# A change to a kernel

A Trainium2 kernel in Tile for eight cores. Each change is traced through the code before it is run; then its result is given, and at the end why.

## The inputs

From the reference program:

~~~python
D_MODEL = 1024
BATCH = 1
SEQ = 2048
DEPTH = 2
CHUNK = 64
N_EVEN = (DEPTH + 1) // 2
N_ODD = DEPTH // 2
A_WIDTH = D_MODEL // 2
A_HEAD_DIM = 128
A_HEADS = A_WIDTH // A_HEAD_DIM
A_SUB = 8
A_NSUB = CHUNK // A_SUB
B_WIDTH = D_MODEL // 2
B_HEAD_DIM = 64
B_HEADS = B_WIDTH // B_HEAD_DIM
B_DECAY_LORA = 64
B_ICL_LORA = 64
B_VRES_LORA = 32
C_WIDTH = D_MODEL
C_BLOCKS = 4
C_BLOCK_DIM = C_WIDTH // C_BLOCKS
C_CONV = 4
C_POW = 8.0
EVEN_SPLITS = (A_WIDTH, 2 * A_WIDTH, 3 * A_WIDTH, 4 * A_WIDTH, 4 * A_WIDTH + B_WIDTH, 4 * A_WIDTH + 2 * B_WIDTH, 4 * A_WIDTH + 3 * B_WIDTH, 4 * A_WIDTH + 4 * B_WIDTH)
EVEN_COLS = 4 * A_WIDTH + 5 * B_WIDTH
ODD_COLS = 2 * C_WIDTH
DEEPNORM_ALPHA = (2.0 * DEPTH) ** 0.25
DEEPNORM_BETA = (8.0 * DEPTH) ** -0.25
LN_EPS = 1e-5
RMS_EPS = 1e-6
B_GN_EPS = B_HEAD_DIM * 1e-5
kernel_name = 'hybrid_hgrn2_rwkv7_rglru_deepnorm_encoder'
_first_inputs = setup_float32
_narrow_inputs = setup_float32
~~~

## The kernel

This version passes the check below. Parts that the changes do not touch are left out, as marked.

~~~python
import ml_dtypes
import numpy as np
import concourse.bass as bass
from concourse import mybir
from concourse.libnrt import PhysicalAddress, get_dma_mask_from_physical
from concourse.replica_groups import logical_to_physical_core_id
ACT = mybir.ActivationFunctionType
ALU = mybir.AluOpType
AX = mybir.AxisListType
BF = mybir.dt.bfloat16
F32 = mybir.dt.float32
U16 = mybir.dt.uint16
GROUPS = [list(range(8))]
SQRT2 = 2.0 ** 0.5
EXPM05 = float(np.exp(-0.5))
LEVELS_A = (1, 2, 4, 8, 16)
LEVELS_B = (1, 2, 4, 8, 16, 32, 64)
def input_shard_spec():
    ax = ("core_a", "core_b", "hbm")
    r = {"ada_w": (None, None, ax), "ada_b": (None, ax), "b_rk": (None, ax, None), "b_w2": (None, None, ax), "b_a2": (None, None, ax)}
    for nm in ("b_w0", "b_a0", "b_kk", "b_ka", "b_gn_g", "b_gn_b"):
        r[nm] = (None, ax)
    return r
def _constants():
# ... lines 25 to 28 left out
    incl = (p <= f).astype(np.float32)
# ... lines 30 to 44 left out
    cf = np.concatenate([eye, np.tile((np.arange(8) % 2)[None, :], (128, 1))], 1).astype(np.float32)
    return c16.astype(ml_dtypes.bfloat16), cu, cf
def kernel(tc, ins, outs):
    nc = tc.nc
    V, S, G, T = nc.vector, nc.scalar, nc.gpsimd, nc.tensor
# ... lines 50 to 52 left out
    c16n, cun, cfn = _constants()
    def tt(out, a, b, op=ALU.mult, e=None):
        (e or V).tensor_tensor(out=out, in0=a, in1=b, op=op)
    def ts(out, a, s1, s2=None, op0=ALU.mult, op1=ALU.add, e=None):
        if s2 is None:
            (e or V).tensor_scalar(out=out, in0=a, scalar1=s1, scalar2=None, op0=op0)
        else:
            (e or V).tensor_scalar(out=out, in0=a, scalar1=s1, scalar2=s2, op0=op0, op1=op1)
    def stt(out, a, s, b, op0=ALU.mult, op1=ALU.add):
        V.scalar_tensor_tensor(out=out, in0=a, scalar=s, in1=b, op0=op0, op1=op1)
    def act(out, a, f, bias=None, scale=None):
        kw = {}
        if bias is not None:
            kw["bias"] = bias
        if scale is not None:
            kw["scale"] = scale
        S.activation(out=out, in_=a, func=f, **kw)
    from contextlib import ExitStack
    with ExitStack() as es:
        sp = es.enter_context(tc.sbuf_pool(name="sp", bufs=1))
        CLS = [(2064, 13), (4224, 10), (8192, 4), (16384, 4)]
        CLSA = [(2048, 8), (4608, 2)]
        SHARED = ("GT", "hp", "wl", "gAt0", "gAt1", "yc", "yn", "CAH", "cxa", "tr", "sin")
        class Pool:
            def __init__(self, cls, pre):
                self.cls, self.pre = cls, pre
            def tile(self, shape, dt, name=None, tag=None):
                n = 4 if dt == F32 else 2
                for d in shape[1:]:
                    n *= d
                if name in SHARED:
                    flat = sp.tile([128, 512], BF, name=name, tag="c1024", bufs=6)
                    v = flat[0:shape[0], 0:n // 2]
                    v = v.bitcast(dt) if dt != BF else v
                    nm = "abcdef"[:len(shape) - 1]
                    return v.rearrange("p (" + " ".join(nm) + ") -> p " + " ".join(nm), **{a: d for a, d in zip(nm, shape[1:])}) if len(shape) > 2 else v
                if n <= 1024:
                    return sp.tile(list(shape), dt, name=name, **({"tag": tag} if tag else {}))
                for sz, bufs in self.cls:
                    if n <= sz:
                        flat = sp.tile([128, sz // 2], BF, name=name, tag=f"{self.pre}{sz}", bufs=bufs)
                        v = flat[0:shape[0], 0:n // 2]
                        if dt != BF:
                            v = v.bitcast(dt)
                        if len(shape) > 2:
                            nm = "abcdef"[:len(shape) - 1]
                            v = v.rearrange("p (" + " ".join(nm) + ") -> p " + " ".join(nm), **{a: d for a, d in zip(nm, shape[1:])})
                        return v
                raise ValueError((name, n))
        cp = sb = Pool(CLS, "c")
        ap_ = Pool(CLSA, "a")
        pz = es.enter_context(tc.psum_pool(name="pz", bufs=6))
        pa = es.enter_context(tc.psum_pool(name="pa", bufs=2))
        def sml(dt=F32, shape=(128, 512)):
            return pz.tile(list(shape), dt, name="sml", tag="sml")
        def smlA(dt=F32, shape=(128, 512)):
            return pa.tile(list(shape), dt, name="smlA", tag="smlA")
        def big(shape=(128, 512), f=None):
            return [(f or sml)(shape=shape) for _ in range(2)]
        def sa_(shape, dt=BF, name="t"):
            return ap_.tile(list(shape), dt, name=name)
        def st(shape, dt=BF, name="t"):
            return sb.tile(list(shape), dt, name=name)
        ld_ = nc.sync.dma_start
        la_ = nc.scalar.dma_start
        cT = cp.tile([128, 8], BF, name="cT")
        SM1 = cp.tile([14, 128], BF, name="SM1")
        cI = cp.tile([128, 128], BF, name="cI")
        ada = cp.tile([128, 2, 8, 384], BF, name="ada")
        xo = cp.tile([128, 2, 1024], BF, name="xo")
        VR = cp.tile([8, 2, 64], BF, name="VR")
# ... lines 124 to 133 left out
        wB = cp.tile([128, 8, 4, 64], BF, name="wB")
        wl = cp.tile([128, 4, 2, 64], BF, name="wl")
        wz = cp.tile([128, 8, 512], BF, name="wz")
        lo2 = cp.tile([128, 64], BF, name="lo2")
        c16 = cp.tile([128, c16n.shape[1] - 128], BF, name="c16")
        cf = cp.tile([128, cfn.shape[1]], F32, name="cf")
        cu = cp.tile([128, cun.shape[1]], U16, name="cu")
# ... lines 141 to 150 left out
        def loads_after_mod0(mo):
            V.tensor_copy(out=wB[0:1, 0, 0, 0:1], in_=mo[0:1, 0:1])
            with tc.manual_schedule(engines={mybir.EngineType.SP}):
                for q in range(4):
                    ld_(out=wB[:, :, q, :], in_=evB[q][:, :, bass.ds(pid * 64, 64)])
        ident = cI[:]
# ... lines 157 to 160 left out
        mA = [cu[:, 32 * i:32 * i + 32] for i in range(6)]
        mB = [cu[:, 192 + 128 * i:192 + 128 * i + 128] for i in range(7)]
        identf = cf[:, 0:128]
        epsc = cp.tile([128, 3], F32, name="epsc")
# ... lines 165 to 167 left out
        def sqrt_warm(after):
            w = cp.tile([1, 2], F32, name="warm")
            ts(w[:, 0:1], after, 0.0, 1.0)
            act(w[:, 1:2], w[:, 0:1], ACT.Sqrt)
        psm = sml(BF, (128, 16))
        T.transpose(psm[:, 0:14], SM1[:], ident[0:14, 0:14])
        sm1 = cp.tile([128, 14], BF, name="sm1")
        V.tensor_copy(out=sm1[:], in_=psm[:, 0:14])
        adab = sm1[:, 0:6].rearrange("p (l g) -> p l g", l=2)
        muz = sm1[:, 6:14].rearrange("p (q m) -> p q m", q=2)
        cth = cp.tile([128, 8], F32, name="cth")
        cond = cp.tile([128, 8], BF, name="cond")
# ... lines 180 to 184 left out
        def mod_send(l):
# ... lines 186 to 189 left out
            mo = cp.tile([128, 4], F32, name=f"mo{l}")
# ... lines 191 to 194 left out
            me = cp.tile([128, 8, 4], F32, name=f"me{l}")
# ... lines 196 to 200 left out
        def mod_recv(l):
            md = cp.tile([128, 24], F32, name=f"md{l}")
            V.tensor_copy(out=md[:].rearrange("p (r i) -> p r i", i=3), in_=mes[l][:, :, 0:3])
            ts(md[:, 8:24], md[:, 8:24], 1.0, op0=ALU.add)
            mods[l] = md
            return md
        mod_send(0)
        md = mod_recv(0)
        hTo = cp.tile([128, 8, 2, 128], BF, name="hTo")
# ... lines 210 to 221 left out
        HH = [cp.tile([128, 2, 8, 2, 2, 128], BF, name=f"H{q}") for q in range(2)]
        H = [HH[q // 2][:, q % 2] for q in range(4)]
        hall = cp.tile([128, 8, 2, 2, 128], BF, name="hall")
        hp = st([128, 2, 2, 128], name="hp")
        wA = cp.tile([128, 8, 4, 128], BF, name="wA")
        gnb = cp.tile([128, 2, 64], BF, name="gnb")
        ang = cp.tile([128, 128], BF, name="ang")
        SM2 = cp.tile([80, 128], BF, name="SM2")
        wo = [None, None]
        lnr = cp.tile([128, 2, 2, 1024], BF, name="lnr")
        V.tensor_copy(out=lo2[0:1, 0:1], in_=hTo[0:1, 7, 0, 0:1])
        with tc.manual_schedule(engines={mybir.EngineType.SP}):
            ld_(out=lo2[0:64, :], in_=ins["b_w2"][0])
            ld_(out=lo2[64:128, :], in_=ins["b_a2"][0])
            ld_(out=c16[:], in_=nc.inline_tensor(np.ascontiguousarray(c16n[:, 128:]), name="c16d")[:])
        PEQ = {mybir.EngineType.PE}
        ORD = tc.manual_schedule(engines={mybir.EngineType.PE, mybir.EngineType.Activation, mybir.EngineType.DVE})
        rst = cp.tile([128, 8, 128], BF, name="rst")
        G.memset(rst[:], 1.0)
        G.memset(rst[:, :, 0:1], 0.0)
        U = [st([128, 1032], name=f"U{q}") for q in range(3)]
        for q in range(3):
            G.memset(U[q][0:64, 0:1], 0.0)
        ORD.__enter__()
        with tc.collective(replica_groups=GROUPS, shared_outs=[h[:] for h in H] + [hall[:]], sems=5) as cc:
            incs = []
            for q in range(4):
                incs.append(cc.remote_dma_broadcast_einops(
                    H[q][:].rearrange("p r k c t -> p r (k c t)"), hTo[:, 2 * q:2 * q + 2].rearrange("p k c t -> p (k c t)"),
                    remote_sem=cc.sems[q], repeat="R p f -> S p R f"))
            wl1 = cp.tile([128, 2, 4, 2, 64], BF, name="wl1")
# ... lines 253 to 280 left out
        vf = cp.tile([128, 8], F32, name="vf")
        V.tensor_copy(out=vf[:], in_=psv[:])
        V.tensor_copy(out=wA[0:1, 0, 0, 0:1], in_=hp[0:1, 0, 0, 0:1])
        with tc.manual_schedule(engines={mybir.EngineType.SP}):
# ... lines 285 to 295 left out
            for i, nm in enumerate(("b_gn_g", "b_gn_b")):
                ld_(out=gnb[:, i, :], in_=ins[nm][0].unsqueeze(0).broadcast_to([128, 64]))
            ld_(out=ang[:], in_=ins["a_norm_g"][0][bass.ds(head * 128, 128)].unsqueeze(0).broadcast_to([128, 128]))
            for l in range(2):
                for i, nm in enumerate(("ln_g", "ln_b")):
                    ld_(out=lnr[:, l, i, :], in_=ins[nm][l].unsqueeze(0).broadcast_to([128, 1024]))
        om = cp.tile([128, 3], F32, name="om")
        ts(om[:], vf[:, 0:3], -1.0, 1.0)
        nkk = cp.tile([128, 1], F32, name="nkk")
        ts(nkk[:], vf[:, 5:6], -1.0)
        half = cp.tile([128, 4], F32, name="half")
        ts(half[:, 0:2], vf[:, 3:5], 0.5)
        ts(half[:, 2:3], vf[:, 6:7], 0.5)
        ts(half[:, 3:4], vf[:, 6:7], -0.5, 1.0)
        P = [[[sml() for n in range(2)] for c in range(2)], [[(sml, smlA)[c]() for n in range(2)] for c in range(2)]]
        def bpass(pr_, ks):
            for k in ks:
                for c in range(2):
                    for n in range(2):
                        T.matmul(P[pr_][c][n][:], lhsT=wB[:, k, 2 * pr_:2 * pr_ + 2, :].rearrange("p q n -> p (q n)"),
                                 rhs=H[k // 2][:, 4 * n:4 * n + 4, k % 2, c, :], start=(k == 0), stop=(k == 7))
        bpass(0, range(8))
        bpass(1, range(6))
        graw = st([128, 1024], name="graw")
        def evac(q, c, n, e):
            pr_, lo = {1: (0, 0), 2: (0, 64), 0: (1, 0), 3: (1, 64)}[q]
            src = P[pr_][c][n][lo:lo + 64, :]
            dst = graw[64 * c:64 * c + 64, 512 * n:512 * n + 512] if q == 3 else U[q][64 * c:64 * c + 64, 1 + 512 * n:513 + 512 * n]
            if e is S:
                act(dst, src, ACT.Copy)
            else:
                e.tensor_copy(out=dst, in_=src)
        def halo_(q):
            V.tensor_copy(out=U[q][64:128, 0:1], in_=U[q][0:64, 1024:1025])
        for n in range(2):
# ... lines 331 to 339 left out
        for c in range(2):
# ... lines 341 to 346 left out
            act(hidf[0:64, 1024 * c:1024 * c + 1024], hidf[0:64, 1024 * c:1024 * c + 1024], ACT.Tanh)
        halo_(1)
        rkv = [st([128, 1024], name=f"lp{q}") for q in range(3)]
        def lerp(q):
            tmp = st([128, 1024], name="lerp_t")
            ts(tmp[:], U[q][:, 0:1024], vf[:, q:q + 1])
            stt(rkv[q][:], U[q][:, 1:1025], om[:, q:q + 1], tmp[:])
        rB, kB, vB = rkv
        lerp(1)
        kkn = st([128, 1024], name="kkn")
        ts(kkn[:], kB[:], nkk[:])
        k2 = st([128, 1024], name="k2")
        tt(k2[:], kkn[:], kkn[:])
        tha = st([128, 1024], F32, name="tha")
        ld = st([128, 1024], F32, name="ld")
        for q, (dst, hc) in enumerate(((ld, 0), (tha, 1))):
            pl = big()
            for n in range(2):
# ... lines 365 to 367 left out
            for n in range(2):
                act(dst[:, 512 * n:512 * n + 512], pl[n][:], ACT.Tanh, scale=0.5, bias=half[:, hc:hc + 1])
        bpass(1, (6, 7))
        pn = big()
# ... lines 372 to 376 left out
        qh = sa_([128, 8, 128], name="qh")
        q0 = sa_([128, 8, 128], name="q0")
        khA = sa_([128, 8, 128], name="khA")
        fA = sa_([128, 1024], F32, name="fA")
        q0f = q0[:].rearrange("p r t -> p (r t)")
        khf = khA[:].rearrange("p r t -> p (r t)")
        qhf = qh[:].rearrange("p r t -> p (r t)")
        def qf_mm(qi):
            pps = []
            for n in range(2):
                pp = sml()
                for k in range(8):
                    T.matmul(pp[:], lhsT=wA[:, k, qi, :], rhs=H[k // 2][:, 4 * n:4 * n + 4, k % 2, bass.ds(par, 1), :].rearrange("p r c t -> p r (c t)"),
                             start=(k == 0), stop=(k == 7))
                pps.append(pp)
            return pps
        pq_ = qf_mm(0)
        ts(ld[:], ld[:], -0.5 * EXPM05, -0.5 * EXPM05)
        Bc = st([128, 8, 128], F32, name="Bc")
        Bcf = Bc[:].rearrange("p j t -> p (j t)")
        V.tensor_tensor_scan(out=Bcf, data0=rst[:].rearrange("p j t -> p (j t)"), data1=ld[:], initial=0.0, op0=ALU.mult, op1=ALU.add)
        cm = cp.tile([128, 8], F32, name="cm")
        V.tensor_copy(out=cm[:], in_=Bc[:, :, 63])
        gs_ = cp.tile([128, 8], F32, name="gs_")
        tt(Bc[:], Bc[:], cm[:].unsqueeze(2).broadcast_to([128, 8, 128]), ALU.subtract)
        S.preload_act_table_set("natural_log_exp_and_others")
        act(rs[:], rs[:], ACT.Ln)
        rsb = st([128, 1024], name="rsb")
        act(rsb[:], rs[:], ACT.Exp, scale=-0.5)
        E1 = st([128, 1024], name="E1")
        E2 = st([128, 1024], name="E2")
        ecn = cp.tile([128, 8], F32, name="ecn")
        ec0 = cp.tile([128, 1], F32, name="ec0")
        act(ecn[:], cm[:], ACT.Exp, scale=-1.0)
        act(E1[:], Bcf, ACT.Exp)
        act(E2[:], Bcf, ACT.Exp, scale=-1.0)
        halo_(2)
        lerp(2)
        for n in range(2):
            evac(0, 0, n, V)
        for n in range(2):
            act(q0f[:, 512 * n:512 * n + 512], pq_[n][:], ACT.Copy)
        pf_ = qf_mm(1)
        for n in range(2):
            evac(0, 1, n, S)
        for c in range(2):
            for n in range(2):
                evac(3, c, n, S)
        iA = sa_([128, 8, 128], name="iA")
        gA = sa_([128, 8, 128], name="gA")
        def ig_mm(rh):
            pi = sml(shape=(128, 2, 2, 128))
            for r in range(2):
                for k in range(8):
                    T.matmul(pi[:, r].rearrange("p q n -> p (q n)"), lhsT=H[k // 2][:, 2 * rh + r, k % 2, bass.ds(par, 1), :].rearrange("p c t -> p (c t)"),
                             rhs=wA[:, k, 2:4, :].rearrange("p q n -> p (q n)"), start=(k == 0), stop=(k == 7))
            rl = slice(2 * rh, 2 * rh + 2)
            act(iA[:, rl], pi[:, :, 0, :], ACT.Copy)
            act(gA[:, rl], pi[:, :, 1, :], ACT.Copy)
        nicl = st([128, 1024], name="nicl")
        ts(nicl[:], tha[:], -0.5, -0.5)
        AR = st([128, 8, 2, 128], name="AR")
        Bt = st([128, 8, 128], name="Bt")
        Kt = st([128, 8, 128], name="Kt")
        def jt(t):
            return t[:].rearrange("p (j t) -> p j t", j=8)
        tt(kkn[:], kkn[:], rsb[:])
        tt(nicl[:], nicl[:], kkn[:])
        tt(AR[:, :, 0, 0], jt(kkn)[:, :, 0], ecn[:])
        tt(AR[:, :, 0, 1:128], jt(kkn)[:, :, 1:128], jt(E1)[:, :, 0:127])
        tt(Bt[:], jt(nicl), jt(E2))
        SC = st([128, 2, 8, 4, 128], name="SC")
        SCf = SC[:].rearrange("p c j q t -> p (c j) q t")
        strict, incl = mask4[:, 0:1, :].broadcast_to([128, 4, 128]), mask4[:, 1:2, :].broadcast_to([128, 4, 128])
        def score_mm(ty, g):
            ps = sml(shape=(128, 4, 128))
            for i in range(4):
                j, pr = 4 * (g % 2) + i, slice(64 * (g // 2), 64 * (g // 2) + 64)
                T.matmul(ps[:, i, :], lhsT=(Bt, Kt)[ty // 2][pr, j, :], rhs=AR[pr, j, ty % 2, :], start=True, stop=True)
            return ps
        def score(ty, gs=range(4)):
            for g in gs:
                gl = slice(4 * g, 4 * g + 4)
                ps = score_mm(ty, g)
                act(SCf[:, gl, ty, :], ps[:], ACT.Copy)
                tt(SCf[:, gl, ty, :], SCf[:, gl, ty, :], incl if ty % 2 else strict, e=G)
        def halves(t, m, odd):
            return t.rearrange("p (b two m) -> p b two m", two=2, m=m)[:, :, odd, :]
        def halves4(t, m, odd):
            return t.rearrange("p g (b two m) -> p g b two m", two=2, m=m)[:, :, :, odd, :]
        idb = ident.unsqueeze(1).broadcast_to([128, 16, 128])
        Y = st([128, 16, 128], name="Y")
        Q = st([128, 16, 128], name="Q")
        G.tensor_copy(out=Y[:], in_=idb)
        G.memset(Q[:], 0.0)
        X = st([128, 16, 128], name="X")
        pns = [score_mm(0, g) for g in range(4)]
        for g in range(4):
            gl = slice(4 * g, 4 * g + 4)
            tt(SCf[:, gl, 0, :], pns[g][:], strict)
            V.copy_predicated(out=halves4(Y[:, gl], 1, 1), mask=halves(mB[0], 1, 1).unsqueeze(1).broadcast_to([128, 4, 64, 1]), data=halves4(SCf[:, gl, 0, :], 1, 1))
            px = sml(BF, (128, 4, 128))
            for i in range(4):
                T.transpose(px[:, i, :], Y[:, 4 * g + i, :], ident)
            act(X[:, gl], px[:], ACT.Copy)
        kfac = st([128, 1024], name="kfac")
        kh = st([128, 1024], name="kh")
        def k_side():
            halo_(0)
            lerp(0)
            ts(kfac[:], tha[:], half[:, 2:3], half[:, 3:4])
            tt(kh[:], kB[:], kfac[:])
            tt(Kt[:], jt(kh), jt(E2))
            tt(AR[:, :, 1, :], jt(rB), jt(E1))
            V.tensor_copy(out=gs_[:], in_=Bc[:, :, 127])
            tt(gs_[:, 0:7], gs_[:, 0:7], cm[:, 1:8], ALU.add)
            act(gs_[:], gs_[:], ACT.Exp)
            act(ec0[:], cm[:, 0:1], ACT.Exp)
        bon = st([128, 1024], name="bon")
        RW = st([128, 2, 8, 2, 64], name="RW")
        TBK = st([128, 8, 2, 2, 64], name="TBK")
        bs = cp.tile([128, 8, 2], F32, name="bs")
        VG = st([128, 8, 2, 2, 64], name="VG")
        gvt = st([128, 8, 2, 64], name="gvt")
        gAt = sa_([128, 8, 128], name="gAt")
        def vg_major(n):
            pt = sml(BF, (128, 4, 2, 128))
            for j in range(4):
                tl = slice(128 * (4 * n + j), 128 * (4 * n + j) + 128)
                T.transpose(pt[:, j, 0, :], vB[:, tl], ident)
                T.transpose(pt[:, j, 1, :], graw[:, tl], ident)
            act(VG[:, 4 * n:4 * n + 4].rearrange("p j q c n -> p j q (c n)"), pt[:], ACT.Copy)
        def token_major(j4s):
            for j4 in j4s:
                pt = sml(BF, (128, 2, 3, 128))
                for jj in range(2):
                    j = 2 * j4 + jj
                    T.transpose(pt[:, jj, 0, :], AR[:, j, 0, :], ident)
                    T.transpose(pt[:, jj, 1, :], Bt[:, j, :], ident)
                    T.transpose(pt[:, jj, 2, :], Kt[:, j, :], ident)
                V.tensor_copy(out=RW[:, :, 2 * j4:2 * j4 + 2, 0, :], in_=pt[:, :, 0, :].rearrange("p j (c n) -> p c j n", c=2))
                act(TBK[:, 2 * j4:2 * j4 + 2].rearrange("p j q c n -> p j q (c n)"), pt[:, :, 1:3, :], ACT.Copy)
        def bonus():
            stt(bon[:], rB[:], vf[:, 7:8], kh[:], op0=ALU.mult, op1=ALU.mult)
            pbn = sml(shape=(128, 8, 2))
            for j in range(8):
                T.matmul(pbn[:, j, :], lhsT=bon[:, 128 * j:128 * j + 128], rhs=bd2, start=True, stop=True)
            V.tensor_copy(out=bs[:], in_=pbn[:])
        DGb = ap_.tile([128, 8, 32], BF, name="DGb")
        G.memset(DGb[:], 0.0)
        PT = sa_([128, 8, 128], name="PT")
        G.memset(PT[:], 0.0)
        lst = {"D": fA[:], "poff": None}
        def a_prep():
            for n in range(2):
                act(fA[:, 512 * n:512 * n + 512], pf_[n][:], ACT.Tanh, scale=0.5)
            ts(khf, fA[:], -0.5, 0.5, e=G)
            ts(fA[:], fA[:], 0.5, 0.5, e=G)
            tt(qhf, q0f, fA[:], e=G)
        def dscore(kk_, qq_):
            pd = smlA(shape=(128, 8, 32))
            for r in range(8):
                for b in range(4):
                    T.matmul(pd[32 * b:32 * b + 32, r, :], lhsT=kk_[:, r, 32 * b:32 * b + 32], rhs=qq_[:, r, 32 * b:32 * b + 32], start=True, stop=True)
            return pd
        def dpred(pd, mask):
            V.copy_predicated(out=DGb[:], mask=mask.unsqueeze(1).broadcast_to([128, 8, 32]), data=pd[:])
        def a_level(li):
            m = (1, 2, 4, 8, 16, 32, 64)[li]
            D = lst["D"]
            nb = 1024 // (2 * m)
            if m <= 16:
                lst["pd"] = (dscore(khA, qh), mA[li + 1])
            else:
                if lst["poff"] is None:
                    lst["poff"] = big((128, 4, 128), smlA)
                poff = lst["poff"]
                for r in range(8):
                    for b in range(128 // (2 * m)):
                        o = 2 * m * b
                        T.matmul(poff[r // 4][o:o + m, r % 4, o + m:o + 2 * m], lhsT=khA[:, r, o:o + m], rhs=qh[:, r, o + m:o + 2 * m], start=True, stop=True)
            Dv = D.rearrange("p (n two) -> p n two", two=2)
            q4 = qhf.rearrange("p (n two m) -> p n two m", two=2, m=m)
            k4 = khf.rearrange("p (n two m) -> p n two m", two=2, m=m)
            tt(q4[:, :, 1, :], q4[:, :, 1, :], Dv[:, :, 0:1].broadcast_to([128, nb, m]), e=G)
            tt(k4[:, :, 0, :], k4[:, :, 0, :], Dv[:, :, 1:2].broadcast_to([128, nb, m]), e=G)
            Dn = ap_.tile([128, nb], F32, name=f"Dn{m}")
            tt(Dn[:], Dv[:, :, 0], Dv[:, :, 1], e=G)
            lst["D"] = Dn[:]
        def mv_():
            for c in range(2):
                pv = sml(shape=(128, 8, 64))
                for j in range(8):
                    T.matmul(pv[:, j, :], lhsT=SC[:, c, j, 2, :], rhs=VG[:, j, 0, c, :], start=True, stop=True)
                act(RW[:, c, :, 1, :], pv[:], ACT.Copy)
        cvf = cp.tile([128, 10, 8], F32, name="cvf")
        hb = cp.tile([128, 2, 8], F32, name="hb")
        sp4 = cp.tile([128, 8], F32, name="sp4")
        sa = cp.tile([128, 8], F32, name="sa")
        nsp4 = cp.tile([128, 8], F32, name="nsp4")
        def vec1():
            psc = sml(BF, (128, 80))
            T.transpose(psc[:], SM2[:], ident[0:80, 0:80])
            V.tensor_copy(out=cvf[:].rearrange("p a b -> p (a b)"), in_=psc[:])
            ts(hb[:], cvf[:, 5:7, :], 0.5)
            ts(sa[:], cvf[:, 7, :], -1.0)
            tt(sa[:], sa[:], cvf[:, 7, :], ALU.min)
            act(sa[:], sa[:], ACT.Exp)
            act(sa[:], sa[:], ACT.Ln, bias=1.0)
            ts(sp4[:], cvf[:, 7, :], -1.0, 0.0, op1=ALU.max)
            tt(sp4[:], sp4[:], sa[:], ALU.add)
            ts(nsp4[:], sp4[:], -4.0)
            ts(sp4[:], sp4[:], 4.0)
        def gate_tanh():
            act(gvt[:], VG[:, :, 1].rearrange("p j c n -> p j (c n)").rearrange("p j (c n) -> p j c n", c=2), ACT.Tanh, scale=0.5)
            act(gAt[:], gA[:], ACT.Tanh, scale=0.5)
        GBt = [None, None]
        def gbt(l):
            gb = big()
            for k in range(8):
                T.matmul(gb[k // 4][:, 128 * (k % 4):128 * (k % 4) + 128], lhsT=mods[l][:, 16 + k:17 + k].broadcast_to([128, 128]), rhs=identf, start=True, stop=True)
            GBt[l] = st([128, 1024], name=f"GBt{l}")
            for n in range(2):
                act(GBt[l][:, 512 * n:512 * n + 512], gb[n][:], ACT.Copy, scale=0.5 / SQRT2)
        P1 = st([128, 2, 8, 64], name="P1")
        P2 = st([128, 2, 8, 64], name="P2")
        def gnw(i):
            return gnb[:, i, :].unsqueeze(1).unsqueeze(1).broadcast_to([128, 2, 8, 64])
        def gn_prep():
            gv = VG[:, :, 1].rearrange("p j c n -> p c j n")
            gt_ = gvt[:].rearrange("p j c n -> p c j n")
            tt(gvt[:], gvt[:], VG[:, :, 1], e=G)
            tt(gvt[:], gvt[:], VG[:, :, 1], ALU.add, e=G)
            tt(P1[:], gnw(0), gt_, e=G)
            tt(P2[:], VG[:, :, 0].rearrange("p j c n -> p c j n"), bs[:].rearrange("p j c -> p c j").unsqueeze(3).broadcast_to([128, 2, 8, 64]), e=G)
            tt(P2[:], P2[:], gnw(1), ALU.add, e=G)
            tt(P2[:], P2[:], gt_, e=G)
        def diag0():
            lst["pd"] = (dscore(khA, q0), mA[0])
        def apred():
            dpred(*lst["pd"])
        def L(f, *a):
            return lambda: f(*a)
        def wo0_load():
            wo[0] = cp.tile([128, 8, 1024], BF, name="wo0")
            ld_(out=wo[0][:], in_=ins["ev_w_out"][0].rearrange("(k p) n -> p k n", p=128))
        MID = {
            1: [L(mod_send, 1), wo0_load, L(ig_mm, 0), L(vg_major, 0)],
            2: [L(token_major, (0, 1)), L(vg_major, 1), L(ig_mm, 1), L(diag0)],
            3: [L(score, 2, (0, 1)), L(token_major, (2, 3)), L(a_level, 0)],
            4: [L(score, 2, (2, 3)), L(score, 1, (0, 1)), L(a_level, 1), L(ig_mm, 2)],
            5: [L(score, 1, (2, 3)), L(mv_), L(a_level, 2), L(ig_mm, 3), L(vec1)],
            6: [L(score, 3), L(a_level, 3), L(gate_tanh), L(gbt, 0)],
        }
        END = {
            1: [L(k_side), L(a_prep)],
            2: [L(apred)],
            3: [L(apred)],
            4: [L(apred), L(bonus), L(mod_recv, 1)],
            5: [L(apred)],
            6: [L(apred)],
        }
        for lv in range(1, 7):
            m = LEVELS_B[lv]
            for g in range(4):
                gl = slice(4 * g, 4 * g + 4)
                pq = sml(shape=(128, 4, 64 // m, m))
                for i in range(4):
                    T.matmul(pq[:, i], lhsT=SCf[:, 4 * g + i, 0, :], rhs=halves(X[:, 4 * g + i, :], m, 0), start=True, stop=True)
                if g == 3:
                    V.tensor_copy(out=halves4(Q[:, gl], m, 0), in_=pq[:])
                else:
                    act(halves4(Q[:, gl], m, 0), pq[:], ACT.Copy)
            for f in MID[lv]:
                f()
            for g in range(4):
                gl = slice(4 * g, 4 * g + 4)
                py = sml(shape=(128, 4, 64 // m, m))
                for i in range(4):
                    T.matmul(py[:, i], lhsT=Q[:, 4 * g + i, :], rhs=halves(Y[:, 4 * g + i, :], m, 1), start=True, stop=True)
                V.copy_predicated(out=halves4(Y[:, gl], m, 1), mask=halves(mB[lv], m, 1).unsqueeze(1).broadcast_to([128, 4, 64 // m, m]), data=py[:])
            if lv < 6:
                m2 = 2 * m
                for g in range(4):
                    gl = slice(4 * g, 4 * g + 4)
                    px = sml(shape=(128, 4, 64 // m2, m2))
                    for i in range(4):
                        T.matmul(px[:, i], lhsT=Y[:, 4 * g + i, :], rhs=halves(ident, m2, 0), start=True, stop=True)
                    if g >= 2:
                        V.tensor_copy(out=halves4(X[:, gl], m2, 0), in_=px[:])
                    else:
                        act(halves4(X[:, gl], m2, 0), px[:], ACT.Copy)
            for f in END[lv]:
                f()
        def wo_scale(l):
            for k in range(8):
                tt(wo[l][:, k, :], wo[l][:, k, :], GBt[l][:], e=G)
        gn_prep()
        tt(gAt[:], gAt[:], gA[:], e=G)
        tt(gA[:], gAt[:], gA[:], ALU.add, e=G)
        tt(gA[:], gA[:], ang[:].unsqueeze(1).broadcast_to([128, 8, 128]), e=G)
        wo_scale(0)
        WZ = st([128, 16, 2, 64], name="WZ")
        RWf = RW[:].rearrange("p c j q n -> p (c j) (q n)")
        for g in range(4):
            pw = sml(shape=(128, 4, 128))
            for i in range(4):
                T.matmul(pw[:, i, :], lhsT=Y[:, 4 * g + i, :], rhs=RWf[:, 4 * g + i, :], start=True, stop=True)
            act(WZ[:, 4 * g:4 * g + 4].rearrange("p j q n -> p j (q n)"), pw[:], ACT.Copy)
        a_level(4)
        apred()
        a_level(5)
        a_level(6)
        D, poff = lst["D"], lst["poff"]
        GT = st([128, 8, 64], name="GT")
        GH = st([128, 8, 64], F32, name="GH")
        pg = sml(shape=(128, 8, 64))
        for j in range(8):
            for c in range(2):
                T.matmul(pg[64 * c:64 * c + 64, j, :], lhsT=WZ[:, 8 * c + j, 0, :], rhs=TBK[:, j, 0, c, :], start=True, stop=True)
        tt(GT[:], pg[:], eye64.unsqueeze(1).broadcast_to([128, 8, 64]), ALU.add)
        ph = sml(shape=(128, 8, 64))
        for j in range(8):
            for c in range(2):
                T.matmul(ph[64 * c:64 * c + 64, j, :], lhsT=TBK[:, j, 0, c, :], rhs=WZ[:, 8 * c + j, 1, :], start=True, stop=False)
                T.matmul(ph[64 * c:64 * c + 64, j, :], lhsT=TBK[:, j, 1, c, :], rhs=VG[:, j, 0, c, :], start=False, stop=True)
        tt(GH[:], ph[:], gs_[:].unsqueeze(2).broadcast_to([128, 8, 64]))
        Rh = st([128, 8, 128], name="Rh")
        for jh in range(2):
# ... lines 706 to 708 left out
                    jj = 4 * jh + j
                    T.matmul(pr_[64 * c:64 * c + 64, j, :], lhsT=WZ[:, 8 * c + jj, 0, :], rhs=SC[:, c, jj, 1, :], start=True, stop=True)
            tt(Rh[:, 4 * jh:4 * jh + 4, :], pr_[:], AR[:, 4 * jh:4 * jh + 4, 1, :], ALU.add)
        for h in range(2):
            rl = slice(4 * h, 4 * h + 4)
            act(PT[0:64, rl, 64:128], poff[h][0:64, :, 64:128], ACT.Copy)
            act(PT[0:32, rl, 32:64], poff[h][0:32, :, 32:64], ACT.Copy)
            act(PT[64:96, rl, 96:128], poff[h][64:96, :, 96:128], ACT.Copy)
        KT = sa_([128, 8, 128], name="KT")
        pk = sml(BF, (128, 8, 128))
        for r in range(8):
            T.transpose(pk[:, r, :], khA[:, r, :], ident)
        act(KT[:], pk[:], ACT.Copy)
        pds = big((128, 4, 128), smlA)
        for r in range(8):
            T.matmul(pds[r // 4][:, r % 4, :], lhsT=KT[:, r, :], rhs=iA[:, r, :], start=True, stop=True)
        SL = sa_([128, 9, 128], F32, name="SL")
        G.memset(SL[:, 0, :], 0.0)
        cD = cp.tile([128, 9], F32, name="cD")
        flag = cp.tile([128, 1], F32, name="flag")
        V.tensor_copy(out=flag[:], in_=cf[:, bass.ds(pid + 128, 1)])
        V.tensor_copy(out=cD[:, 0:1], in_=flag[:])
# ... lines 731 to 734 left out
        def sl_step(r):
            stt(SL[:, r + 1, :], SL[:, r, :], D[:, r:r + 1], pds[r // 4][:, r % 4, :])
        def sl_end():
            V.tensor_copy(out=sfin[:], in_=SL[:, 8, :])
        def cd_step(r):
            tt(cD[:, r + 1:r + 2], cD[:, r:r + 1], D[:, r:r + 1])
        def pt_diag(b):
            bl = slice(32 * b, 32 * b + 32)
            V.tensor_copy(out=PT[bl, :, bl], in_=DGb[bl])
        def st_step(r):
            stt(STt[:, r, :], sin[:], cD[:, r:r + 1], SL[:, r, :])
        def sin_():
            V.tensor_copy(out=sin[:], in_=sall[:, bass.ds(head * 2, 1), :].rearrange("p r n -> p (r n)"))
# ... lines 748 to 750 left out
        SBb = cp.tile([128, 8, 2, 64], BF, name="SBb")
        SBa = cp.tile([128, 8, 128], BF, name="SBa")
        pys = [None, None]
        def gn_ops(c):
            py = pys[c]
            Ysq = st([128, 8, 64], F32, name="Ysq")
            s1 = cp.tile([128, 8], F32, name=f"s1{c}")
            s2 = cp.tile([128, 8], F32, name=f"s2{c}")
            m2 = cp.tile([128, 8], F32, name=f"m2{c}")
            yc = sb.tile([128, 8, 64], BF, name="yc", tag="yc")
            yn = sb.tile([128, 8, 64], BF, name="yn", tag="yn")
            def bc(t):
                return t[:].unsqueeze(2).broadcast_to([128, 8, 64])
# ... lines 764 to 773 left out
        FILL = {0: [[lambda r=r: sl_step(r)] for r in range(8)], 1: []}
# ... lines 775 to 819 left out
        os_ = cp.tile([128, 8], F32, name="os_")
        V.tensor_reduce(out=os_[:], in_=osq[:], axis=AX.X, op=ALU.add)
# ... lines 822 to 824 left out
        V.reciprocal(out=os_[:], in_=os_[:])
        on = sa_([128, 8, 128], name="on")
# ... lines 827 to 830 left out
        RCa = cp.tile([128, 8, 128], BF, name="RCa")
        RCb = cp.tile([128, 2, 8, 64], BF, name="RCb")
# ... lines 833 to 839 left out
        DW = st([128, 8, 4, 128], name="DW")
        for m in range(8):
            for kk in range(4):
                act(DW[:, m, kk, :], ident, ACT.Copy, scale=cvf[:, kk, m:m + 1])
        w1 = []
        for i in range(2):
            w = cp.tile([128, 8, 1024], BF, name=f"w1{i}")
            nc.sync.dma_start(out=w[:], in_=ins["od_w_in"][0].rearrange("(k p) n -> p k n", p=128)[:, :, 1024 * i:1024 * i + 1024])
            w1.append(w)
        wo[1] = cp.tile([128, 8, 1024], BF, name="wo1")
        nc.sync.dma_start(out=wo[1][:], in_=ins["od_w_out"][0].rearrange("(k p) n -> p k n", p=128))
        wg = cp.tile([128, 2, 8, 256], BF, name="wg")
        for i, nm in enumerate(("od_wa", "od_wx")):
            nc.sync.dma_start(out=wg[:, i], in_=ins[nm][0].rearrange("g (m p) n -> p (g m) n", p=128))
        wo_scale(1)
        def outproj(mix, xin, l, korder, each=None):
            py = [big() for _ in range(2)]
            for c in range(2):
                for n in range(2):
                    T.matmul(py[c][n][:], lhsT=ident, rhs=xin[:, c, 512 * n:512 * n + 512], start=True, stop=False)
            for k in korder:
                if each is not None:
                    each(k)
                for c in range(2):
                    for n in range(2):
                        T.matmul(py[c][n][:], lhsT=mix(k, c), rhs=wo[l][:, k, 512 * n:512 * n + 512], start=False, stop=(k == korder[-1]))
            return py
        def lnorm(py, l, xn, done=None):
            st6 = sb.tile([128, 2, 2, 6], F32, name="st6", tag="st6")
            mv = sb.tile([128, 2, 3], F32, name="mv", tag="mv")
# ... lines 870 to 896 left out
        a1 = cp.tile([128, 2, 8], F32, name="a1")
# ... lines 898 to 913 left out
        V.tensor_copy(out=tail[:], in_=h1[:, :, :, 128:131])
# ... lines 915 to 918 left out
        HL = st([128, 17, 8, 3], name="HL")
# ... lines 920 to 928 left out
        XC = st([128, 8, 2, 132], name="XC")
# ... lines 930 to 938 left out
        ssum = cp.tile([128, 8, 2], F32, name="ssum")
        def proj(m0):
            pt = sml(shape=(128, 2, 256))
            for mm in range(2):
                m = m0 + mm
                for k in range(8):
                    T.matmul(pt[:, mm, :], lhsT=w1[m // 8][:, k, 128 * (m % 8):128 * (m % 8) + 128], rhs=h1[:, k, :, 3:131], start=(k == 0), stop=(k == 7))
            return pt
        def xproj(g):
            pt = proj(2 * g)
            act(XC[:, 2 * g:2 * g + 2, :, 3:131], pt[:].rearrange("p m (c t) -> p m c t", c=2), ACT.Copy)
        def halo():
            ph = smlA(shape=(128, 8, 2, 3))
            for m in range(8):
                for k in range(8):
                    T.matmul(ph[:, m], lhsT=w1[0][:, k, 128 * m:128 * m + 128], rhs=h1[:, k, :, 0:3], start=(k == 0), stop=(k == 7))
            V.tensor_copy(out=XC[:, :, :, 0:3], in_=ph[:])
# ... lines 956 to 980 left out
        def gproj(g):
            pt = proj(8 + 2 * g)
            ml = slice(2 * g, 2 * g + 2)
            act(g1t[:, ml], pt[:], ACT.Tanh, scale=0.5)
            stt(sg[:, ml], g1t[:, ml], 1.0, pt[:], op0=ALU.add, op1=ALU.mult)
        with tc.manual_schedule(engines=PEQ):
# ... lines 987 to 1001 left out
        as_ = cp.tile([128, 8, 2], F32, name="as_")
        V.tensor_copy(out=as_[:], in_=a4[:, :, :, 0])
        V.memset(a4[:, :, :, 0], 0.0)
        h4 = hs[:].rearrange("p m (c t) -> p m c t", c=2)
        def scan(g):
            gl = slice(2 * g, 2 * g + 2)
            V.tensor_tensor_scan(out=hs[:, gl].rearrange("p m t -> p (m t)"), data0=av[:, gl].rearrange("p m t -> p (m t)"),
                                 data1=Tt[:, gl].rearrange("p m t -> p (m t)"), initial=0.0, op0=ALU.mult, op1=ALU.add)
# ... lines 1010 to 1016 left out
        cxo = cp.tile([128, 8, 2, 2], F32, name="cxo")
# ... lines 1018 to 1020 left out
        V.tensor_copy(out=cxo[:, :, :, 1], in_=h4[:, :, :, 127])
        cxa = cp.tile([128, 8, 32], F32, name="cxa")
# ... lines 1023 to 1026 left out
        CAH = cp.tile([128, 2, 8, 2, 8], F32, name="CAH")
# ... lines 1028 to 1031 left out
        PHs = cp.tile([128, 8, 17], F32, name="PHs")
        V.memset(PHs[:, :, 0:1], 0.0)
        PHo = cp.tile([128, 8, 16], F32, name="PHo")
        V.tensor_tensor_scan(out=PHo[:].rearrange("p m s -> p (m s)"), data0=CAH[:, 0].rearrange("p m c r -> p (m c r)"),
                             data1=CAH[:, 1].rearrange("p m c r -> p (m c r)"), initial=0.0, op0=ALU.mult, op1=ALU.add)
        V.tensor_copy(out=PHs[:, :, 1:17], in_=PHo[:])
        hin = cp.tile([128, 8, 2], F32, name="hin")
# ... lines 1039 to 1044 left out
        def gated(k):
            if k % 2 == 0:
                g, gl = k // 2, slice(k, k + 2)
                scan(g)
                tt(mix1[:, gl].rearrange("p m c t -> p m (c t)"), hs[:, gl], sg[:, gl])
        xn1 = st([128, 2, 1024], name="xn1")
        py1 = outproj(lambda k, c: mix1[:, k, c, :], x1, 1, range(8), gated)
        OA = [cp.tile([128, 7, 1024], BF, name=f"OA{c}") for c in range(2)]
        od = outs[0][0].rearrange("(c r p) d -> p c r d", c=2, p=128)
        def done(c):
            tt(xn1[:, c, :], xn1[:, c, :], lnr[:, 1, 0, :])
            tt(xn1[:, c, :], xn1[:, c, :], lnr[:, 1, 1, :], ALU.add)
        lnorm(py1, 1, xn1, done)
        SRC = ((1, 2, 3), (4, 5), (6, 7))
# ... lines 1059 to 1080 left out
~~~

## The check

Each version is built for the chip and then run in the instruction-level simulator with its race detector on. The run must end, and the outputs must be finite and agree with the reference within bounds. A version can fail by a data race, a semaphore race, a deadlock, NaN or inf, wrong values, a read of memory that it has not written, or a refusal by the build. The simulator fills memory that was never written with NaN and refuses most reads of bytes that still belong to an earlier tile. Tile gives a tile its slot at its first write; tiles of one tag take their slots in the order in which the code first writes them, while other ready work may be reordered; a deadlock over slots is found when the kernel is built. The race detector takes semaphore waits and drains, with what follows from them, as order. Queue order serves between TensorE's matmuls and transposes, except in the row-tile case below; on another engine it does not order a compute instruction's write after an earlier compute instruction's read, whatever the distance. It also counts as data races, when nothing orders them, two engines on one PSUM bank and 32-partition quadrant, reads included; two matmuls from different row tiles of one tiling mode into one bank and quadrant; and two Pool instructions in which different Q7 cores both read or both write the same 16 partitions, the cores being counted from each operand's start partition. A wait on an engine's compute instruction covers its earlier compute instructions. Most reads of SBUF or PSUM bytes last written under another tensor's name are refused, padding included.

## Change 1, to the kernel above

~~~diff
--- before.py
+++ after.py
@@ -235,7 +235,7 @@
             ld_(out=lo2[64:128, :], in_=ins["b_a2"][0])
             ld_(out=c16[:], in_=nc.inline_tensor(np.ascontiguousarray(c16n[:, 128:]), name="c16d")[:])
         PEQ = {mybir.EngineType.PE}
-        ORD = tc.manual_schedule(engines={mybir.EngineType.PE, mybir.EngineType.Activation, mybir.EngineType.DVE})
+        ORD = tc.manual_schedule(engines={mybir.EngineType.PE, mybir.EngineType.Activation, mybir.EngineType.DVE, mybir.EngineType.Pool})
         rst = cp.tile([128, 8, 128], BF, name="rst")
         G.memset(rst[:], 1.0)
         G.memset(rst[:, :, 0:1], 0.0)
@@ -307,6 +307,15 @@
         ts(half[:, 0:2], vf[:, 3:5], 0.5)
         ts(half[:, 2:3], vf[:, 6:7], 0.5)
         ts(half[:, 3:4], vf[:, 6:7], -0.5, 1.0)
+        idb = ident.unsqueeze(1).broadcast_to([128, 16, 128])
+        Y = st([128, 16, 128], name="Y")
+        Q = st([128, 16, 128], name="Q")
+        G.tensor_copy(out=Y[:], in_=idb)
+        G.memset(Q[:], 0.0)
+        DGb = ap_.tile([128, 8, 32], BF, name="DGb")
+        PT = sa_([128, 8, 128], name="PT")
+        G.memset(DGb[:], 0.0)
+        G.memset(PT[:], 0.0)
         P = [[[sml() for n in range(2)] for c in range(2)], [[(sml, smlA)[c]() for n in range(2)] for c in range(2)]]
         def bpass(pr_, ks):
             for k in ks:
@@ -357,6 +366,8 @@
         ts(kkn[:], kB[:], nkk[:])
         k2 = st([128, 1024], name="k2")
         tt(k2[:], kkn[:], kkn[:])
+        halo_(2)
+        lerp(2)
         tha = st([128, 1024], F32, name="tha")
         ld = st([128, 1024], F32, name="ld")
         for q, (dst, hc) in enumerate(((ld, 0), (tha, 1))):
@@ -407,21 +418,38 @@
         E2 = st([128, 1024], name="E2")
         ecn = cp.tile([128, 8], F32, name="ecn")
         ec0 = cp.tile([128, 1], F32, name="ec0")
+        for n in range(2):
+            act(q0f[:, 512 * n:512 * n + 512], pq_[n][:], ACT.Copy)
         act(ecn[:], cm[:], ACT.Exp, scale=-1.0)
         act(E1[:], Bcf, ACT.Exp)
         act(E2[:], Bcf, ACT.Exp, scale=-1.0)
-        halo_(2)
-        lerp(2)
-        for n in range(2):
-            evac(0, 0, n, V)
-        for n in range(2):
-            act(q0f[:, 512 * n:512 * n + 512], pq_[n][:], ACT.Copy)
+        cvf = cp.tile([128, 10, 8], F32, name="cvf")
+        hb = cp.tile([128, 2, 8], F32, name="hb")
+        sp4 = cp.tile([128, 8], F32, name="sp4")
+        sa = cp.tile([128, 8], F32, name="sa")
+        nsp4 = cp.tile([128, 8], F32, name="nsp4")
+        psc = sml(BF, (128, 80))
+        T.transpose(psc[:], SM2[:], ident[0:80, 0:80])
+        V.tensor_copy(out=cvf[:].rearrange("p a b -> p (a b)"), in_=psc[:])
+        ts(hb[:], cvf[:, 5:7, :], 0.5)
+        ts(sa[:], cvf[:, 7, :], -1.0)
+        tt(sa[:], sa[:], cvf[:, 7, :], ALU.min)
+        act(sa[:], sa[:], ACT.Exp)
+        act(sa[:], sa[:], ACT.Ln, bias=1.0)
+        def vec1():
+            ts(sp4[:], cvf[:, 7, :], -1.0, 0.0, op1=ALU.max)
+            tt(sp4[:], sp4[:], sa[:], ALU.add)
+            ts(nsp4[:], sp4[:], -4.0)
+            ts(sp4[:], sp4[:], 4.0)
         pf_ = qf_mm(1)
         for n in range(2):
-            evac(0, 1, n, S)
-        for c in range(2):
+            evac(0, 0, n, S)
+        def rg_evac():
             for n in range(2):
-                evac(3, c, n, S)
+                evac(0, 1, n, S)
+            for c in range(2):
+                for n in range(2):
+                    evac(3, c, n, S)
         iA = sa_([128, 8, 128], name="iA")
         gA = sa_([128, 8, 128], name="gA")
         def ig_mm(rh):
@@ -458,18 +486,20 @@
             for g in gs:
                 gl = slice(4 * g, 4 * g + 4)
                 ps = score_mm(ty, g)
+                if ty == 3:
+                    tt(SCf[:, gl, ty, :], ps[:], incl)
+                    continue
                 act(SCf[:, gl, ty, :], ps[:], ACT.Copy)
                 tt(SCf[:, gl, ty, :], SCf[:, gl, ty, :], incl if ty % 2 else strict, e=G)
         def halves(t, m, odd):
             return t.rearrange("p (b two m) -> p b two m", two=2, m=m)[:, :, odd, :]
         def halves4(t, m, odd):
             return t.rearrange("p g (b two m) -> p g b two m", two=2, m=m)[:, :, :, odd, :]
-        idb = ident.unsqueeze(1).broadcast_to([128, 16, 128])
-        Y = st([128, 16, 128], name="Y")
-        Q = st([128, 16, 128], name="Q")
-        G.tensor_copy(out=Y[:], in_=idb)
-        G.memset(Q[:], 0.0)
         X = st([128, 16, 128], name="X")
+        kfac = st([128, 1024], name="kfac")
+        kh = st([128, 1024], name="kh")
+        ts(kfac[:], tha[:], half[:, 2:3], half[:, 3:4])
+        tt(kh[:], kB[:], kfac[:])
         pns = [score_mm(0, g) for g in range(4)]
         for g in range(4):
             gl = slice(4 * g, 4 * g + 4)
@@ -479,14 +509,11 @@
             for i in range(4):
                 T.transpose(px[:, i, :], Y[:, 4 * g + i, :], ident)
             act(X[:, gl], px[:], ACT.Copy)
-        kfac = st([128, 1024], name="kfac")
-        kh = st([128, 1024], name="kh")
         def k_side():
+            tt(Kt[:], jt(kh), jt(E2))
             halo_(0)
             lerp(0)
-            ts(kfac[:], tha[:], half[:, 2:3], half[:, 3:4])
-            tt(kh[:], kB[:], kfac[:])
-            tt(Kt[:], jt(kh), jt(E2))
+        def r_side():
             tt(AR[:, :, 1, :], jt(rB), jt(E1))
             V.tensor_copy(out=gs_[:], in_=Bc[:, :, 127])
             tt(gs_[:, 0:7], gs_[:, 0:7], cm[:, 1:8], ALU.add)
@@ -522,17 +549,14 @@
             for j in range(8):
                 T.matmul(pbn[:, j, :], lhsT=bon[:, 128 * j:128 * j + 128], rhs=bd2, start=True, stop=True)
             V.tensor_copy(out=bs[:], in_=pbn[:])
-        DGb = ap_.tile([128, 8, 32], BF, name="DGb")
-        G.memset(DGb[:], 0.0)
-        PT = sa_([128, 8, 128], name="PT")
-        G.memset(PT[:], 0.0)
         lst = {"D": fA[:], "poff": None}
-        def a_prep():
+        def f_tanh():
             for n in range(2):
                 act(fA[:, 512 * n:512 * n + 512], pf_[n][:], ACT.Tanh, scale=0.5)
-            ts(khf, fA[:], -0.5, 0.5, e=G)
-            ts(fA[:], fA[:], 0.5, 0.5, e=G)
-            tt(qhf, q0f, fA[:], e=G)
+        def a_prep():
+            ts(khf, fA[:], -0.5, 0.5)
+            ts(fA[:], fA[:], 0.5, 0.5)
+            tt(qhf, q0f, fA[:])
         def dscore(kk_, qq_):
             pd = smlA(shape=(128, 8, 32))
             for r in range(8):
@@ -546,7 +570,7 @@
             D = lst["D"]
             nb = 1024 // (2 * m)
             if m <= 16:
-                lst["pd"] = (dscore(khA, qh), mA[li + 1])
+                lst.setdefault("q", []).append((dscore(khA, qh), mA[li + 1]))
             else:
                 if lst["poff"] is None:
                     lst["poff"] = big((128, 4, 128), smlA)
@@ -569,24 +593,6 @@
                 for j in range(8):
                     T.matmul(pv[:, j, :], lhsT=SC[:, c, j, 2, :], rhs=VG[:, j, 0, c, :], start=True, stop=True)
                 act(RW[:, c, :, 1, :], pv[:], ACT.Copy)
-        cvf = cp.tile([128, 10, 8], F32, name="cvf")
-        hb = cp.tile([128, 2, 8], F32, name="hb")
-        sp4 = cp.tile([128, 8], F32, name="sp4")
-        sa = cp.tile([128, 8], F32, name="sa")
-        nsp4 = cp.tile([128, 8], F32, name="nsp4")
-        def vec1():
-            psc = sml(BF, (128, 80))
-            T.transpose(psc[:], SM2[:], ident[0:80, 0:80])
-            V.tensor_copy(out=cvf[:].rearrange("p a b -> p (a b)"), in_=psc[:])
-            ts(hb[:], cvf[:, 5:7, :], 0.5)
-            ts(sa[:], cvf[:, 7, :], -1.0)
-            tt(sa[:], sa[:], cvf[:, 7, :], ALU.min)
-            act(sa[:], sa[:], ACT.Exp)
-            act(sa[:], sa[:], ACT.Ln, bias=1.0)
-            ts(sp4[:], cvf[:, 7, :], -1.0, 0.0, op1=ALU.max)
-            tt(sp4[:], sp4[:], sa[:], ALU.add)
-            ts(nsp4[:], sp4[:], -4.0)
-            ts(sp4[:], sp4[:], 4.0)
         def gate_tanh():
             act(gvt[:], VG[:, :, 1].rearrange("p j c n -> p j (c n)").rearrange("p j (c n) -> p j c n", c=2), ACT.Tanh, scale=0.5)
             act(gAt[:], gA[:], ACT.Tanh, scale=0.5)
@@ -603,38 +609,44 @@
         def gnw(i):
             return gnb[:, i, :].unsqueeze(1).unsqueeze(1).broadcast_to([128, 2, 8, 64])
         def gn_prep():
-            gv = VG[:, :, 1].rearrange("p j c n -> p c j n")
             gt_ = gvt[:].rearrange("p j c n -> p c j n")
-            tt(gvt[:], gvt[:], VG[:, :, 1], e=G)
-            tt(gvt[:], gvt[:], VG[:, :, 1], ALU.add, e=G)
-            tt(P1[:], gnw(0), gt_, e=G)
             tt(P2[:], VG[:, :, 0].rearrange("p j c n -> p c j n"), bs[:].rearrange("p j c -> p c j").unsqueeze(3).broadcast_to([128, 2, 8, 64]), e=G)
             tt(P2[:], P2[:], gnw(1), ALU.add, e=G)
+            stt(gvt[:], gvt[:], 1.0, VG[:, :, 1], op0=ALU.add, op1=ALU.mult)
+            tt(P1[:], gnw(0), gt_, e=G)
             tt(P2[:], P2[:], gt_, e=G)
+        def ga_prep():
+            stt(gAt[:], gAt[:], 1.0, gA[:], op0=ALU.add, op1=ALU.mult)
+            tt(gA[:], gAt[:], ang[:].unsqueeze(1).broadcast_to([128, 8, 128]), e=G)
+        def wo_scale(l, ks, e):
+            for k in ks:
+                tt(wo[l][:, k, :], wo[l][:, k, :], GBt[l][:], e=e)
         def diag0():
-            lst["pd"] = (dscore(khA, q0), mA[0])
+            lst["q"] = [(dscore(khA, q0), mA[0])]
         def apred():
-            dpred(*lst["pd"])
+            for x in lst["q"]:
+                dpred(*x)
+            lst["q"] = []
         def L(f, *a):
             return lambda: f(*a)
         def wo0_load():
             wo[0] = cp.tile([128, 8, 1024], BF, name="wo0")
             ld_(out=wo[0][:], in_=ins["ev_w_out"][0].rearrange("(k p) n -> p k n", p=128))
         MID = {
-            1: [L(mod_send, 1), wo0_load, L(ig_mm, 0), L(vg_major, 0)],
-            2: [L(token_major, (0, 1)), L(vg_major, 1), L(ig_mm, 1), L(diag0)],
-            3: [L(score, 2, (0, 1)), L(token_major, (2, 3)), L(a_level, 0)],
+            1: [L(ig_mm, 0), L(rg_evac)],
+            2: [L(token_major, (0, 1)), L(f_tanh), L(ig_mm, 1), L(vg_major, 0)],
+            3: [L(score, 2, (0, 1)), L(token_major, (2, 3)), L(diag0), L(vg_major, 1)],
             4: [L(score, 2, (2, 3)), L(score, 1, (0, 1)), L(a_level, 1), L(ig_mm, 2)],
-            5: [L(score, 1, (2, 3)), L(mv_), L(a_level, 2), L(ig_mm, 3), L(vec1)],
-            6: [L(score, 3), L(a_level, 3), L(gate_tanh), L(gbt, 0)],
+            5: [L(score, 1, (2, 3)), L(ig_mm, 3), L(mv_), L(gate_tanh), L(a_level, 3), L(gbt, 0)],
+            6: [L(score, 3), L(apred), L(a_level, 5)],
         }
         END = {
-            1: [L(k_side), L(a_prep)],
-            2: [L(apred)],
-            3: [L(apred)],
-            4: [L(apred), L(bonus), L(mod_recv, 1)],
-            5: [L(apred)],
-            6: [L(apred)],
+            1: [L(k_side), L(mod_send, 1), wo0_load, L(vec1)],
+            2: [L(a_prep), L(r_side)],
+            3: [L(apred), L(a_level, 0), L(bonus)],
+            4: [L(apred), L(a_level, 2), L(apred), L(mod_recv, 1)],
+            5: [L(apred), L(a_level, 4), L(gn_prep), L(wo_scale, 0, (0, 1), V)],
+            6: [L(a_level, 6), L(ga_prep), L(wo_scale, 0, (2, 3), V)],
         }
         for lv in range(1, 7):
             m = LEVELS_B[lv]
@@ -668,14 +680,6 @@
                         act(halves4(X[:, gl], m2, 0), px[:], ACT.Copy)
             for f in END[lv]:
                 f()
-        def wo_scale(l):
-            for k in range(8):
-                tt(wo[l][:, k, :], wo[l][:, k, :], GBt[l][:], e=G)
-        gn_prep()
-        tt(gAt[:], gAt[:], gA[:], e=G)
-        tt(gA[:], gAt[:], gA[:], ALU.add, e=G)
-        tt(gA[:], gA[:], ang[:].unsqueeze(1).broadcast_to([128, 8, 128]), e=G)
-        wo_scale(0)
         WZ = st([128, 16, 2, 64], name="WZ")
         RWf = RW[:].rearrange("p c j q n -> p (c j) (q n)")
         for g in range(4):
@@ -683,11 +687,8 @@
             for i in range(4):
                 T.matmul(pw[:, i, :], lhsT=Y[:, 4 * g + i, :], rhs=RWf[:, 4 * g + i, :], start=True, stop=True)
             act(WZ[:, 4 * g:4 * g + 4].rearrange("p j q n -> p j (q n)"), pw[:], ACT.Copy)
-        a_level(4)
-        apred()
-        a_level(5)
-        a_level(6)
         D, poff = lst["D"], lst["poff"]
+        wo_scale(0, (4, 5), V)
         GT = st([128, 8, 64], name="GT")
         GH = st([128, 8, 64], F32, name="GH")
         pg = sml(shape=(128, 8, 64))
@@ -709,6 +710,7 @@
                     jj = 4 * jh + j
                     T.matmul(pr_[64 * c:64 * c + 64, j, :], lhsT=WZ[:, 8 * c + jj, 0, :], rhs=SC[:, c, jj, 1, :], start=True, stop=True)
             tt(Rh[:, 4 * jh:4 * jh + 4, :], pr_[:], AR[:, 4 * jh:4 * jh + 4, 1, :], ALU.add)
+        wo_scale(0, (6, 7), V)
         for h in range(2):
             rl = slice(4 * h, 4 * h + 4)
             act(PT[0:64, rl, 64:128], poff[h][0:64, :, 64:128], ACT.Copy)
@@ -851,7 +853,7 @@
         wg = cp.tile([128, 2, 8, 256], BF, name="wg")
         for i, nm in enumerate(("od_wa", "od_wx")):
             nc.sync.dma_start(out=wg[:, i], in_=ins[nm][0].rearrange("g (m p) n -> p (g m) n", p=128))
-        wo_scale(1)
+        wo_scale(1, range(8), G)
         def outproj(mix, xin, l, korder, each=None):
             py = [big() for _ in range(2)]
             for c in range(2):
~~~

### Trace

1. Hunks in order.
 - `ORD` also covers Pool.
 - `Y`, `Q` (tag c4224), `DGb`, and `PT` (a2048) are created and filled on Pool before `P`.
 - `halo_(2)`/`lerp(2)` go before `tha`/`ld`.
 - The `q0f` copies go before the Exps. `cvf`..`nsp4` and most of `vec1` go up, with one `sml` tile `psc`. `evac(0,0)` moves to Scalar after `qf_mm(1)`; `rg_evac` defers the other evacuations of `P[1]`.
 - `score` with `ty == 3` becomes one Vector op from PSUM.
 - `kfac`/`kh` go before `pns`; `k_side` is split with `r_side`.
 - `a_prep` goes to Vector, with `f_tanh` apart; `lst["q"]` is a list of pending `smlA` tiles.
 - `gn_prep`, `ga_prep` and `wo_scale(l, ks, e)` are rewritten; MID/END are reordered; the blocks after the loop move into it.

2. Pool order. Does an in-order Pool wait on something behind it? Pool now runs as written: `rst`, `U` memsets, `Y`, `Q`, `DGb`, `PT`, then `score` masks, `a_level` products and `gn_prep`. Each reads data produced by lines above it: `Y` needs only `ident`, the memsets nothing. `wo_scale(1, range(8), G)` needs `wo[1]`, in c16384 with 4 slots: `wo0`, two `w1`, and the slot of `HH`, `ada` or `SC`. `HH` is last read by `ig_mm(3)` in MID[5] among the printed lines, so there is room unless a left-out line keeps it or `SC`. Hidden Pool work in `mod_send` is left out and is not guessed at.

3. c4224, 10 slots. Y, Q, X, AR, RW, TBK, VG, WZ are 4096 bytes; so are xo, wB, hTo, and fp32 tha, ld, Bc; `cu` has at least 192 + 7*128 = 1088 columns, 2176 bytes. At `tha`/`ld`: xo, cu, wB, Y, Q, tha, ld = 7, plus perhaps `hidf` = 8. `bpass(1,(6,7))` ends wB before Bc.
 In MID[2]: xo, cu, AR, Y, Q, X, Bc, RW, TBK, VG = 10, since tha ended at the moved `ts(kfac[:], tha[:], ...)`. Exactly full. If a left-out tile made 11, would VG hang? VG's write on Scalar would wait for `V.tensor_copy(out=gs_[:], in_=Bc[:, :, 127])` in END[2]. Vector reaches it: level 2 `Q` copies, `f_tanh` and `ig_mm(1)` all precede VG on Scalar. PSUM would hold the VG tile and px0, px1, leaving three slots for PE, while Vector evacuates px2 and px3. So Bc is released either way. At WZ the printed set is xo, cu, AR, Y, Q, X, RW, TBK, VG, WZ, at most 10.

4. `sml`, 6 slots. `P` takes 6 `sml` and 2 `smlA`. `P[1][0]` now keeps two until `rg_evac` in MID[1], because `evac(3, 0, n, S)` is still to come; `pf_` keeps two until `f_tanh` in MID[2]. Two are free when `pns = [score_mm(0, g) for g in range(4)]` runs. Does pns[2] lock PE? It waits for a release of pns[0], by `tt(SCf[:, gl, 0, :], pns[g][:], strict)` on Vector. Vector's earlier work (`kfac`, `kh`, `Bt`) needs nothing from PE after score 0. This resolves, since the order is per engine.
 Level 1 goes on with two slots: pq0..pq3 are each evacuated at once, `ig_mm(0)` takes one, then `rg_evac` frees two. Level 2: `token_major` one at a time, then `f_tanh` frees the rest. `psc` is copied out at once, after `pq_` is read by the moved `q0f` copies.

5. `smlA`, 2 slots. `P[1][1]` is freed by `rg_evac`. Trips: diag0 (MID3) one; END3 `apred` frees it; a_level(0) one; a_level(1) in MID4 a second; END4 `apred` frees both; a_level(2), `apred`; a_level(3) MID5, `apred` END5; a_level(4) END5, `apred` MID6; a_level(5) takes both `poff`; a_level(6) reuses them. Never three at once. `pds` waits for the `PT` copies from `poff`, which depend on nothing behind it.

6. Is the level arithmetic preserved? Levels 0..6 each run once in order, and each `dscore` is written before that level's `tt(q4...)`/`tt(k4...)`. diag0 in MID3 follows `a_prep` in END2, which follows `f_tanh`. Masks are applied mA[0], mA[1], mA[2], mA[3], mA[4], mA[5]. `D, poff` are read after END6. Unchanged values.

7. Producers before readers. `Kt` (k_side, END1) precedes token_major and score 2. `AR[:, :, 1]` (r_side, END2) precedes score 1 in MID4. U[0] is complete after `rg_evac` (MID1), before `halo_(0)` (END1). `graw` is written in MID1, read by vg_major in MID2/3. VG is complete in MID3, before `mv_` and `gate_tanh` in MID5. SC type 2 is complete in MID4. gA gets its four parts in MID1, 2, 4, 5, the last just before `gate_tanh`. `bs` comes from `bonus` in END3, with kh and rB made; `gn_prep` is END5. `GBt[0]` is MID5, `wo[0]` END1, first `wo_scale` END5. `U[2]`: the evacuations of q=1 and q=2 stand in left-out lines; the printed sections from `lerp(1)` on contain none, and the left-out gaps there read as the `pl` and `pn` matmuls, so `halo_(2)` after `lerp(1)` most likely still follows them.

8. Rewritten math. `stt(gvt[:], gvt[:], 1.0, VG[:, :, 1], add, mult)` is (t+1)v, as t*v+v was. `ga_prep` likewise, then times `ang`. P2 is built with `gnw(1)` then `gt_`, as before; `gt_` views gvt after the Vector write. `wo_scale` covers k 0..7 in four pairs for l=0 and range(8) for l=1.

9. Legality. Score type 3 has one PSUM input and one SBUF mask, starting at partition 0; the Trainium skill on PSUM allows one PSUM tensor input on VectorE. `evac(0,0,n,S)` reads PSUM on ScalarE. No Pool operand is in PSUM. All added Pool operations start at partition 0 over 128 partitions, so each core stays on its own 16. Matmuls from different row tiles in `score_mm` still go to separate `ps` tiles.

10. c2064, 13 slots. Room remains. a2048, 8 slots: qh, q0, khA, iA, gA, gAt, PT, Dn1 are 8; KT comes after q0's last read in diag0. PT's earlier write only changes who comes first.

11. In-place and WAR. `ts(khf, fA)`, then `ts(fA, fA)` on Vector, and gA written on Pool after Vector reads it: all are ordinary tile accesses inside the tracked context, so a wait is generated for each. `mod_send(1)` now sits in END1, still before `wo0_load` (it frees `ada`) and before `mod_recv(1)` in END4; its own lines are left out, so its semaphores cannot be checked.

12. Weighing. The riskiest new access is the first write of pns[2] with two `sml` slots free; it is closed by `tt(SCf[:, gl, 0, :], pns[g][:], strict)` on Vector, which needs no later PE work. Next is the full c4224 in MID[2], which drains through the `gs_` copy. No printed line yields a wrong value or an unordered access. Forecast: it passes, with a slot deadlock or hidden Pool ordering as the remaining risk.

Verdict before the run: it passes the check (chance of passing: 79 in 100).

### Result

The version passed the check.

## Why change 1 passed

A near version read memory that it had not written, or went out of bounds:

~~~text
concourse.bass_interp.WorkerFailure: Worker process crashed during simulation: 2 (exit code 1), 3 (exit code 1), 4 (exit code 1)
Worker 2 raised RuntimeError: Attempt to read data for sbuf tensor gA_567 (id: 80) accessed memory that's partially uninitialized
(The other workers' errors are in this exception's `raised`, and on stderr.)
~~~

From that version to this one:

~~~diff
--- before.py
+++ after.py
@@ -638,6 +638,6 @@
             3: [L(score, 2, (0, 1)), L(token_major, (2, 3)), L(diag0), L(vg_major, 1)],
             4: [L(score, 2, (2, 3)), L(score, 1, (0, 1)), L(a_level, 1), L(ig_mm, 2)],
-            5: [L(score, 1, (2, 3)), L(mv_), L(gate_tanh), L(a_level, 3), L(ig_mm, 3), L(gbt, 0)],
-            6: [L(score, 3), L(a_level, 5)],
+            5: [L(score, 1, (2, 3)), L(ig_mm, 3), L(mv_), L(gate_tanh), L(a_level, 3), L(gbt, 0)],
+            6: [L(score, 3), L(apred), L(a_level, 5)],
         }
         END = {
@@ -689,4 +689,5 @@
             act(WZ[:, 4 * g:4 * g + 4].rearrange("p j q n -> p j (q n)"), pw[:], ACT.Copy)
         D, poff = lst["D"], lst["poff"]
+        wo_scale(0, (4, 5), V)
         GT = st([128, 8, 64], name="GT")
         GH = st([128, 8, 64], F32, name="GH")
@@ -710,4 +711,5 @@
                     T.matmul(pr_[64 * c:64 * c + 64, j, :], lhsT=WZ[:, 8 * c + jj, 0, :], rhs=SC[:, c, jj, 1, :], start=True, stop=True)
             tt(Rh[:, 4 * jh:4 * jh + 4, :], pr_[:], AR[:, 4 * jh:4 * jh + 4, 1, :], ALU.add)
+        wo_scale(0, (6, 7), V)
         for h in range(2):
             rl = slice(4 * h, 4 * h + 4)
~~~

The place that broke in the near version is the first whole-tile read of `gA`. `ig_mm(rh)` writes only `gA[:, rl]` with `rl = slice(2 * rh, 2 * rh + 2)`, so four calls are needed to fill 8 rows. `gate_tanh` reads all 8 at once: `act(gAt[:], gA[:], ACT.Tanh, scale=0.5)`. The version that passed places `ig_mm` 0, 1 and 2 in MID[1], MID[2] and MID[4], and MID[5] runs `L(ig_mm, 3)`, then `L(mv_)`, then `L(gate_tanh)`.

The near version had `L(gate_tanh)` ahead of `L(ig_mm, 3)`. Rows 6 and 7 were then unwritten, which fits the message: `gA_567` "accessed memory that's partially uninitialized". The message does not name the reader, but `ga_prep` in END[6] and everything after the loop come later than `ig_mm(3)` in both versions, which leaves the `gate_tanh` activation. The kernel before the change was protected by stage: `ig_mm(3)` in MID[5], `gate_tanh` in MID[6].

The rule comes from the code and the message: Tile tracks accesses in the order written, so a read placed before its producer gets no dependency on it.

The same hunk adds `L(apred)` in MID[6]. Without it, the pair queued by `a_level(4)` with `mA[5]` is never passed to `dpred`. The other two hunks add the `wo_scale` calls for k 4 to 7. Neither addition touches `gA`, and a version that lacks only one of them was not run.

On a chip. No chip run of this version is shown, and a pass in the simulator leaves that open.

The trace in hindsight. The forecast was right. Step 7 decided it: it lists `gA`'s four parts in MID1, 2, 4 and 5, "the last just before `gate_tanh`", which is exactly the order the near version broke; only `mv_` stands between. Steps 5 and 6 also closed the second half of that hunk: step 5 places the `apred` after `a_level(4)` in MID6, and step 6 lists mA[5] among the masks applied. No step that the verdict rests on is false. Step 1 is too broad where it says that the blocks after the loop move into it: `wo_scale(0, (4, 5), V)` and `wo_scale(0, (6, 7), V)` stay after the loop, as the four pairs of step 8 allow. Step 2 counts the `rst` and `U` memsets in the fixed Pool order, but they are written before `ORD.__enter__()`; nothing in the verdict turns on that.

Step 12 ranked the PSUM slots and the c4224 pool above the `gA` order. The pass settles that no slot deadlock arises in `sml`, `smlA`, c4224 or a2048 as built. Step 7 on the `U[2]` evacuations, steps 2 and 11 on `mod_send`, and step 3 on `hidf` rested on left-out lines or a guess.

To carry over. When calls are reshuffled in a stage table, list for each whole-tile read the partial writes that fill the tile, and check that the last of them is placed before the read, within one stage's list as well as across stages.
